# A change to a kernel

A Trainium2 kernel in Tile for eight cores. Each change is traced through the code before it is run; then its result is given, and at the end why.

## The inputs

From the reference program:

~~~python
D_MODEL = 1024
BATCH = 1
SEQ = 256
DEPTH = 1
N_HEADS = 8
HEAD_DIM = 128
ATTN_WIDTH = N_HEADS * HEAD_DIM
CONV_WIDTH = 1024
CONV_K = 3
MOBA_BLOCK = 256
MOBA_TOPK = 3
Q_CHUNK = 8
N_BUCKETS = 32
MAX_DISTANCE = 128
EPS = 1e-6
IN_WIDTHS = (ATTN_WIDTH, ATTN_WIDTH, ATTN_WIDTH, ATTN_WIDTH,
             CONV_WIDTH, CONV_WIDTH, CONV_WIDTH, CONV_WIDTH,
             D_MODEL, D_MODEL)
IN_COLS = sum(IN_WIDTHS)
IN_OFFSETS = tuple(int(o) for o in np.cumsum(IN_WIDTHS)[:-1])
kernel_name = "moba_shortconv_gated_hybrid_layer"
_drawn_inputs = setup_float32
def setup_float32(seed: int = 0) -> dict:
    key = jax.random.key(0)
    ks = jax.random.split(key, 13)
    nrm = jax.random.normal
    f32 = jnp.float32
    return {
        "x": nrm(ks[0], (BATCH, SEQ, D_MODEL), f32),
        "c": nrm(ks[1], (BATCH, D_MODEL), f32),
        "norm_g": 1.0 + 0.05 * nrm(ks[2], (DEPTH, D_MODEL), f32),
        "w_ada": 0.5 * D_MODEL ** -0.5 * nrm(ks[3], (DEPTH, D_MODEL, 3 * D_MODEL), f32),
        "b_ada": 0.1 * nrm(ks[4], (DEPTH, 3 * D_MODEL), f32),
        "w_in": D_MODEL ** -0.5 * nrm(ks[5], (DEPTH, D_MODEL, IN_COLS), f32),
        "conv_w": CONV_K ** -0.5 * nrm(ks[6], (DEPTH, CONV_K, CONV_WIDTH), f32),
        "w_o_attn": ATTN_WIDTH ** -0.5 * nrm(ks[7], (DEPTH, ATTN_WIDTH, D_MODEL), f32),
        "w_o_conv": CONV_WIDTH ** -0.5 * nrm(ks[8], (DEPTH, CONV_WIDTH, D_MODEL), f32),
        "w_out": D_MODEL ** -0.5 * nrm(ks[9], (DEPTH, D_MODEL, D_MODEL), f32),
        "rel_bias": 0.5 * nrm(ks[10], (N_BUCKETS, N_HEADS), f32),
        "final_g": 1.0 + 0.05 * nrm(ks[11], (D_MODEL,), f32),
    }
def setup_float32(seed=0):
    import zlib
    import numpy as np
    out = dict(_drawn_inputs(seed))
    spreads = {}
    factors = {'norm_g': 3.329, 'rel_bias': 4.818}
    for name, (base, spread) in spreads.items():
        noise = np.random.default_rng([zlib.crc32(name.encode()), seed]).standard_normal(out[name].shape)
        drawn = base * np.exp(spread * noise) if base else spread * noise
        out[name] = __import__('jax').numpy.asarray(drawn.astype(out[name].dtype))
    for name, factor in factors.items():
        out[name] = (out[name] * factor).astype(out[name].dtype)
    return out
def setup_inputs():
    return {k: jnp.asarray(v).astype(jnp.bfloat16) for k, v in setup_float32(0).items()}
~~~

## The kernel

This version passes the check below.

~~~python
import math
from contextlib import ExitStack
import ml_dtypes
import numpy as np
from concourse import bass, mybir
BF = mybir.dt.bfloat16
F32 = mybir.dt.float32
ALU = mybir.AluOpType
ACT = mybir.ActivationFunctionType
AX = mybir.AxisListType
MESH = ("core_a", "core_b", "hbm")
PAIR = ("core_a", "core_b")
MASK = -1.0e30
def input_shard_spec():
    return {
        "x": (None, MESH, None),
        "c": (None, MESH),
        "w_ada": (None, MESH, None),
        "conv_w": (None, None, PAIR),
        "w_o_attn": (None, PAIR, None),
        "w_o_conv": (None, PAIR, None),
        "w_out": (None, None, MESH),
        "rel_bias": (None, PAIR),
        "final_g": (MESH,),
    }
def _buckets(n):
    n = np.asarray(n)
    nf = np.maximum(n, 1).astype(np.float32)
    large = 16 + (np.log(nf / np.float32(16)) / np.float32(math.log(8.0)) * np.float32(16)).astype(np.int32)
    return np.where(n < 16, n, np.minimum(large, 31))
def _bucket_table():
    t = np.zeros((2, 33, 384), np.float32)
    for j in range(256):
        t[0, int(_buckets(255 - j)), j] = 1.0
    t[0, 32, 256:] = MASK
    t[1, 32, :] = MASK
    t[1, 32, 255] = 0.0
    return t.reshape(66, 384).astype(ml_dtypes.bfloat16)
def _role_table():
    t = np.zeros((2, 128, 4), np.float32)
    t[0, :, 0:3] = (1.0, 0.0, 128 ** -0.5)
    t[1, :, 0:3] = (0.0, 1.0, 1.0)
    return t.reshape(256, 4)
def _after(tc, later, earlier, why):
    tc.add_manual_dep(
        later.ins,
        earlier.ins.name,
        mybir.DependencyInfo(mybir.DependencyClass.Sync, mybir.DependencyReason.DATA),
        reason=why,
    )
def kernel(tc, ins, outs):
    nc = tc.nc
    out = outs[0]
    V, S, G, T, SY = nc.vector, nc.scalar, nc.gpsimd, nc.tensor, nc.sync
    x, c, norm_g, w_ada, b_ada, w_in = (ins[k] for k in ("x", "c", "norm_g", "w_ada", "b_ada", "w_in"))
    conv_w, w_oa, w_oc, w_out = (ins[k] for k in ("conv_w", "w_o_attn", "w_o_conv", "w_out"))
    rel_bias, final_g = ins["rel_bias"], ins["final_g"]
    oh_d = nc.inline_tensor(_bucket_table(), name="oh_tab")
    role_d = nc.inline_tensor(_role_table(), name="role_tab")
    groups = [list(range(8))]
    with (
        tc.sbuf_pool(name="sb", bufs=1) as sb,
        tc.psum_pool(name="ps", bufs=1) as ps,
    ):
        def bank(shape, dt, name):
            return ps.tile(shape, dt, name=name, tag="bank", bufs=8)
        def tile(shape, dt, name):
            return sb.tile(shape, dt, name=name)
        modp = tile([128, 16], F32, "modp")
        mod_all = tile([128, 8, 16], F32, "mod_all")
        gatep = tile([128, 8], F32, "gatep")
        gate_all = tile([128, 8, 8], F32, "gate_all")
        g_own = [tile([128, 2, 128], BF, f"g_own{t}") for t in range(2)]
        yp = tile([128, 2, 8, 128], BF, "yp")
        y_all = [tile([128, 8, 128], BF, f"y_all{t}") for t in range(2)]
        m_own = [tile([128, 128], BF, f"m_own{t}") for t in range(2)]
        m_all = [tile([128, 8, 128], BF, f"m_all{t}") for t in range(2)]
        z_own = [tile([128, 128], BF, f"z_own{t}") for t in range(2)]
        z_all = [tile([128, 8, 128], BF, f"z_all{t}") for t in range(2)]
        sq = [tile([128, 1], F32, f"sq{t}") for t in range(2)]
        sq_all = [tile([128, 8, 1], F32, f"sq_all{t}") for t in range(2)]
        xs = [tile([128, 128], BF, f"xs{i}") for i in range(2)]
        xa = [tile([128, 8, 128], BF, f"xa{i}") for i in range(2)]
        x32 = tile([32, 8, 128], BF, "x32")
        xo = tile([32, 8, 128], BF, "xo")
        shared = [t[:] for t in (mod_all, gate_all, *xa, xo, *y_all, *m_all, *z_all, *sq_all)]
        with tc.manual_schedule():
            S.preload_act_table_set("natural_log_exp_and_others")
            pida = S.partition_id()
            oh = tile([33, 384], BF, "oh")
            S.dma_start(out=oh[:], in_=oh_d[bass.ds((pida & 1) * 33, 33), :])
            rel = tile([33, 2], BF, "rel")
            V.memset(rel[:], 1.0)
            S.dma_start(out=rel[0:32, :], in_=rel_bias[:, :])
            ngr = tile([8, 128], BF, "ngr")
            S.dma_start(out=ngr[:], in_=norm_g[0].rearrange("(k p) -> k p", p=128))
            role = tile([128, 4], F32, "role")
            S.dma_start(out=role[:], in_=role_d[bass.ds((pida & 1) * 128, 128), :])
            ones = tile([128, 224], BF, "ones")
            V.memset(ones[:], 1.0)
            warm = tile([128, 512], BF, "warm")
            V.memset(warm[:], 0.0)
            wada = tile([128, 3072], BF, "wada")
            x16 = tile([128, 256], BF, "x16")
            SY.dma_start(out=x16[:], in_=x[0].rearrange("r (q f) -> (r q) f", q=4))
            SY.dma_start(out=wada[:, 0:1024], in_=w_ada[0][:, 0:1024])
            SY.dma_start(out=wada[:, 1024:2048], in_=w_ada[0][:, 1024:2048])
            ccol = tile([128, 1], BF, "ccol")
            G.dma_start(out=ccol[:], in_=c[0].unsqueeze(1))
            brow = tile([16, 128], BF, "brow")
            G.dma_start(out=brow[:], in_=b_ada[0][0:2048].rearrange("(k p) -> k p", p=128))
            stack = ExitStack()
            cc = stack.enter_context(tc.collective(replica_groups=groups, shared_outs=shared, sems=10))
            ident = tile([128, 128], BF, "ident")
            G.affine_select(
                out=ident[:], in_=ones[:, 0:128], pattern=[[-1, 128]], compare_op=ALU.is_equal, fill=0.0,
                base=0, channel_multiplier=1,
            )
            blk = tile([128, 32], F32, "blk")
            G.affine_select(
                out=blk[:], in_=ones[:, 0:32], pattern=[[-4, 32]], compare_op=ALU.is_ge, fill=0.0,
                base=0, channel_multiplier=1,
            )
            G.affine_select(
                out=blk[:], in_=blk[:], pattern=[[4, 32]], compare_op=ALU.is_ge, fill=0.0,
                base=3, channel_multiplier=-1,
            )
            eps = tile([128, 1], F32, "eps")
            V.memset(eps[:], 1e-6)
            def send(i, dst, src):
                cc.remote_dma_broadcast_einops(dst[:], src[:], remote_sem=cc.sems[i], repeat="R p f -> S p R f")
            def recv(i, dst):
                cc.wait_inc(cc.sems[i], 16, acquire=[dst[:]])
            pid = SY.partition_id()
            w_v = w_in[0].rearrange("(k p) n -> p k n", p=128)
            w4 = [tile([128, 8, 256], BF, f"w4_{i}") for i in range(4)]
            def load4(i, ks=slice(0, 8)):
                par = pid & 1
                off = (par * 5120, par * 5120 + 1024, par * 2048 + 2048, par * 4096 + 3072)[i]
                return SY.dma_start(out=w4[i][:, ks, :], in_=w_v[:, ks, bass.ds(off + (pid >> 1) * 256, 256)])
            load4(0)
            junk = tile([128, 512], BF, "junk")
            ms = tile([128, 1], F32, "ms")
            V.tensor_tensor_reduce(
                out=junk[:, 0:256], in0=x16[:], in1=x16[:], scale=1.0 / 1024.0, scalar=0.25e-6,
                op0=ALU.mult, op1=ALU.add, accum_out=ms[:],
            )
            pwarm = bank([128, 512], F32, "pwarm")
            def spin(n):
                T.matmul(pwarm[:, 0:n], lhsT=warm[:, 0:128], rhs=warm[:, 0:n], start=True, stop=True)
            for _ in range(4):
                spin(512)
            px = bank([128, 2, 128], BF, "px")
            for j in range(2):
                T.transpose(px[:, j, :], x16[:, j * 128 : (j + 1) * 128], ident[:])
            spin(256)
            pss = bank([128, 32], F32, "pss")
            T.matmul(pss[:], lhsT=ms[:].to_broadcast([128, 128]), rhs=blk[:], start=True, stop=True)
            e = tile([128, 1], F32, "e")
            S.activation(e[:], ccol[:], ACT.Exp, scale=-1.0)
            var = tile([128, 32], F32, "var")
            S.activation(var[:], pss[:], ACT.Ln)
            rs = tile([128, 32], F32, "rs")
            S.activation(rs[:], var[:], ACT.Exp, scale=-0.5)
            S.preload_act_table_set("exp_and_others")
            sc = tile([128, 1], BF, "sc")
            V.tensor_scalar(out=e[:], in0=e[:], scalar1=1.0, scalar2=None, op0=ALU.add)
            V.reciprocal(e[:], e[:])
            V.tensor_tensor(out=sc[:], in0=ccol[:], in1=e[:], op=ALU.mult)
            pm = bank([128, 16], F32, "pm")
            def cols(lo, n):
                for b in range(lo, lo + n):
                    T.matmul(pm[:, b : b + 1], lhsT=wada[:, b * 128 : (b + 1) * 128], rhs=sc[:], start=True, stop=True)
            spin(512)
            spin(512)
            pb = bank([128, 16], BF, "pb")
            T.transpose(pb[:], brow[:], ident[0:16, 0:16])
            cols(0, 8)
            cols(8, 8)
            b8 = tile([128, 16], F32, "b8")
            for i in range(2):
                V.tensor_tensor(
                    out=xs[i][:].rearrange("p (q c r) -> p q c r", q=2, c=2),
                    in0=px[:].rearrange("p c (r q) -> p q c r", q=4)[:, 2 * i : 2 * i + 2],
                    in1=rs[:].unsqueeze(1).unsqueeze(1).to_broadcast([128, 2, 2, 32]), op=ALU.mult,
                )
            V.tensor_scalar(out=b8[:], in0=pb[:], scalar1=0.125, scalar2=None, op0=ALU.mult)
            i_mod = V.scalar_tensor_tensor(out=modp[:], in0=pm[:], scalar=1.0, in1=b8[:], op0=ALU.mult, op1=ALU.add)
            send(8, xa[0], xs[0])
            send(0, mod_all, modp)
            send(9, xa[1], xs[1])
            recv(0, mod_all)
            for i in range(2):
                recv(8 + i, xa[i])
            rev = tile([128, 128], BF, "rev")
            G.affine_select(
                out=rev[:], in_=ones[:, 0:128], pattern=[[1, 128]], compare_op=ALU.is_equal, fill=0.0,
                base=-127, channel_multiplier=1,
            )
            sel = tile([32, 224], BF, "sel")
            G.affine_select(
                out=sel[:], in_=ones[0:32, :], pattern=[[-1, 224]], compare_op=ALU.is_equal, fill=0.0,
                base=96, channel_multiplier=1,
            )
            u = [tile([128, 258], BF, f"u{h}") for h in range(2)]
            for h in range(2):
                G.memset(u[h][:, 0:2], 0.0)
            pidv = V.partition_id()
            spin(512)
            spin(512)
            png = bank([128, 8], BF, "png")
            T.transpose(png[:], ngr[:], ident[0:8, 0:8])
            erow = tile([2, 384], BF, "erow")
            _after(tc, load4(1, slice(0, 4)), i_mod, "keep the first exchanges ahead of the weight stream")
            load4(1, slice(4, 8))
            rows = tile([14, 128], BF, "rows")
            SY.dma_start(out=rows[0:6, :], in_=conv_w[0].rearrange("j (h p) -> (j h) p", p=128))
            SY.dma_start(out=rows[6:14, :], in_=b_ada[0][2048:3072].rearrange("(k p) -> k p", p=128))
            load4(3)
            toep = tile([128, 2, 256], BF, "toep")
            pe2 = bank([2, 384], F32, "pe2")
            T.matmul(pe2[:], lhsT=rel[:], rhs=oh[:], start=True, stop=True)
            S.copy(erow[:], pe2[:])
            for _ in range(3):
                spin(512)
            ng = tile([128, 8], F32, "ng")
            V.tensor_copy(out=ng[:], in_=png[:])
            mods = tile([128, 16], F32, "mods")
            V.tensor_reduce(out=mods[:], in_=mod_all[:].rearrange("p r b -> p b r"), axis=AX.X, op=ALU.add)
            gs = tile([128, 8], F32, "gs")
            V.scalar_tensor_tensor(out=gs[:], in0=mods[:, 8:16], scalar=1.0, in1=ng[:], op0=ALU.add, op1=ALU.mult)
            hT = [tile([128, 256], BF, f"hT{k}") for k in range(8)]
            def modulate(k):
                src = xa[k // 4][:, :, (k % 4) * 32 : (k % 4 + 1) * 32]
                dst = hT[k][:].rearrange("p (R r) -> p R r", r=32)
                if k % 4 != 1:
                    V.tensor_scalar(
                        out=dst, in0=src, scalar1=gs[:, k : k + 1], scalar2=mods[:, k : k + 1], op0=ALU.mult, op1=ALU.add
                    )
                else:
                    S.activation(dst, src, ACT.Identity, scale=gs[:, k : k + 1], bias=mods[:, k : k + 1])
            for k in range(8):
                modulate(k)
            def proj(i, h, p=None, ks=range(8)):
                p = p or bank([128, 256], F32, f"pj{i}{h}")
                for k in ks:
                    T.matmul(
                        p[:], lhsT=w4[i][:, k, h * 128 : (h + 1) * 128], rhs=hT[k][:], start=(k == 0), stop=(k == 7)
                    )
                return p
            qT = [tile([128, 256], BF, f"qT{h}") for h in range(2)]
            kT = [tile([128, 256], BF, f"kT{h}") for h in range(2)]
            y0 = tile([128, 256], BF, "y0")
            pq = [bank([128, 256], F32, f"pq{h}") for h in range(2)]
            for k in range(8):
                for h in range(2):
                    proj(0, h, pq[h], (k,))
            for h in range(2):
                er = erow[h : h + 1, :]
                SY.dma_start(out=toep[:, h, :], in_=bass.AP(er.tensor, er.offset, [list(er.ap[0]), [1, 128], [1, 256]]))
            load4(2)
            SY.dma_start(out=x32[:], in_=x[0].rearrange("r (S f) -> r S f", f=128))
            SY.dma_start(out=wada[:, 2048:3072], in_=w_ada[0][:, 2048:3072])
            wm = [tile([128, 8, 128], BF, f"wm{i}") for i in range(2)]
            def load_m(i):
                SY.dma_start(out=wm[i][:], in_=w_v[:, :, bass.ds(pid * 128 + 8192 + i * 1024, 128)])
            wo = tile([128, 2, 1024], BF, "wo")
            with tc.If((pid & 1) == 0) as cmp:
                SY.dma_start(out=wo[:], in_=w_oa[0].rearrange("(h p) n -> p h n", p=128))
            with cmp.Else():
                SY.dma_start(out=wo[:], in_=w_oc[0].rearrange("(h p) n -> p h n", p=128))
            load_m(0)
            load_m(1)
            wout = tile([128, 8, 128], BF, "wout")
            SY.dma_start(out=wout[:], in_=w_out[0].rearrange("(k p) n -> p k n", p=128))
            fg = tile([128, 128], BF, "fg")
            SY.dma_start(out=fg[:], in_=final_g[:].unsqueeze(0).to_broadcast([128, 128]))
            for h in range(2):
                S.activation(qT[h][:], pq[h][:], ACT.Copy, scale=role[:, 2:3])
            p = proj(1, 0)
            prr = bank([128, 14], BF, "prr")
            T.transpose(prr[:], rows[:], ident[0:14, 0:14])
            V.tensor_copy(out=kT[0][:], in_=p[:])
            V.tensor_tensor(out=u[0][:, 2:258], in0=qT[0][:], in1=kT[0][:], op=ALU.mult)
            rt = tile([128, 14], F32, "rt")
            V.tensor_copy(out=rt[:], in_=prr[:])
            taps = tile([128, 6], F32, "taps")
            V.tensor_scalar(out=taps[:], in0=rt[:, 0:6], scalar1=role[:, 1:2], scalar2=None, op0=ALU.mult)
            dg = tile([128, 3, 128], BF, "dg")
            for j in range(3):
                G.tensor_scalar(
                    out=dg[:, j, :], in0=ident[:], scalar1=taps[:, 2 * j + 1 : 2 * j + 2], scalar2=None, op0=ALU.mult
                )
            S.activation(y0[:], u[0][:, 2:258], ACT.Identity, scale=taps[:, 4:5], bias=role[:, 0:1])
            p = proj(1, 1)
            V.tensor_copy(out=kT[1][:], in_=p[:])
            V.tensor_tensor(out=u[1][:, 2:258], in0=qT[1][:], in1=kT[1][:], op=ALU.mult)
            def tap(j):
                V.scalar_tensor_tensor(
                    out=y0[:], in0=u[0][:, j : j + 256], scalar=taps[:, 2 * j : 2 * j + 1], in1=y0[:],
                    op0=ALU.mult, op1=ALU.add,
                )
            tap(1)
            pg = [bank([128, 256], F32, f"pg{h}") for h in range(2)]
            proj(3, 0, pg[0], range(0, 4))
            nmax = [tile([128, 1], F32, f"nmax{j}") for j in range(4)]
            ssum = [tile([128, 2], F32, f"ssum{h}") for h in range(2)]
            dp = tile([128, 4, 128], BF, "dp")
            pp = [tile([128, 384], BF, f"pp{h}") for h in range(2)]
            seg = ((0, 128), (128, 384))
            for h in range(2):
                for t in range(2):
                    a, b = seg[t]
                    w = b - a
                    j = 2 * h + t
                    pl = bank([128, 256], F32, f"pl{j}")
                    T.matmul(pl[:, 0:w], lhsT=qT[h][:, t * 128 : (t + 1) * 128], rhs=kT[h][:, 0:w], start=True, stop=False)
                    T.matmul(pl[:, 0:w], lhsT=rev[:], rhs=toep[:, h, 256 - w : 256], start=False, stop=True)
                    V.tensor_reduce(out=nmax[j][:], in_=pl[:, 0:w], axis=AX.X, op=ALU.max, negate=True)
                    S.activation(
                        pp[h][:, a:b], pl[:, 0:w], ACT.Exp, bias=nmax[j][:], accum_out=ssum[h][:, t : t + 1]
                    )
            proj(3, 0, pg[0], range(4, 8))
            proj(3, 1, pg[1])
            tap(0)
            def norm(h):
                V.reciprocal(ssum[h][:], ssum[h][:])
                for t in range(2):
                    V.tensor_scalar(
                        out=dp[:, 2 * h + t, :], in0=ident[:], scalar1=ssum[h][:, t : t + 1], scalar2=None, op0=ALU.mult
                    )
            tg = [tile([128, 256], BF, f"tg{h}") for h in range(2)]
            sg = tile([128, 2, 256], BF, "sg")
            norm(0)
            for h in range(2):
                S.activation(tg[h][:], pg[h][:], ACT.Tanh, scale=0.5)
            norm(1)
            for h in range(2):
                V.scalar_tensor_tensor(out=sg[:, h, :], in0=tg[h][:], scalar=1.0, in1=pg[h][:], op0=ALU.add, op1=ALU.mult)
            V.tensor_tensor(out=sg[:, 0, :], in0=sg[:, 0, :], in1=y0[:], op=ALU.mult)
            vv = [tile([128, 256], BF, f"vv{t}") for t in range(2)]
            def values(t):
                pv = bank([128, 256], F32, f"pv{t}")
                for k in range(8):
                    T.matmul(
                        pv[:], lhsT=hT[k][:, t * 128 : (t + 1) * 128], rhs=w4[2][:, k, :], start=(k == 0), stop=(k == 7)
                    )
                S.copy(vv[t][:], pv[:])
            pT = [tile([128, 2, 128 * (t + 1)], BF, f"pT{t}") for t in range(2)]
            def weights(t):
                pt = bank([128, 2, 128 * (t + 1)], F32, f"pt{t}")
                for h in range(2):
                    for i in range(t + 1):
                        T.matmul(
                            pt[:, h, i * 128 : (i + 1) * 128], lhsT=pp[h][:, (t + i) * 128 : (t + i + 1) * 128],
                            rhs=dp[:, 2 * h + t, :], start=True, stop=True,
                        )
                S.copy(pT[t][:], pt[:])
            def mix(t):
                p = bank([128, 2, 128], F32, f"pa{t}")
                for h in range(2):
                    for i in range(t + 1):
                        T.matmul(
                            p[:, h, :], lhsT=vv[i][:, h * 128 : (h + 1) * 128], rhs=pT[t][:, h, i * 128 : (i + 1) * 128],
                            start=(i == 0), stop=(i == t),
                        )
                V.tensor_tensor(out=g_own[t][:], in0=p[:], in1=sg[:, :, t * 128 : (t + 1) * 128], op=ALU.mult)
            def project(t):
                for b in range(0, 8, 2):
                    p = bank([128, 2, 128], F32, f"yb{b}{t}")
                    for i in range(2):
                        for h in range(2):
                            T.matmul(
                                p[:, i, :], lhsT=wo[:, h, (b + i) * 128 : (b + i + 1) * 128], rhs=g_own[t][:, h, :],
                                start=(h == 0), stop=(h == 1),
                            )
                    if b % 4 == 0:
                        V.tensor_copy(out=yp[:, t, b : b + 2, :], in_=p[:])
                    else:
                        S.copy(yp[:, t, b : b + 2, :], p[:])
                cc.remote_dma_broadcast_einops(
                    y_all[t][:], yp[:, t], remote_sem=cc.sems[2 + t], rearrange="R p S f -> S p R f"
                )
            pmm = {}
            tm = [tile([128, 2, 128], BF, f"tm{t}") for t in range(2)]
            def mproj(t, i):
                pmm[t, i] = bank([128, 128], F32, f"pmm{t}{i}")
                for k in range(8):
                    T.matmul(
                        pmm[t, i][:], lhsT=wm[i][:, k, :], rhs=hT[k][:, t * 128 : (t + 1) * 128],
                        start=(k == 0), stop=(k == 7),
                    )
            def gate(t, i):
                return S.activation(tm[t][:, i, :], pmm[t, i][:], ACT.Tanh, scale=0.5)
            values(0)
            weights(0)
            weights(1)
            pc = bank([128, 256], F32, "pc")
            for j in range(3):
                T.matmul(pc[:], lhsT=dg[:, j, :], rhs=u[1][:, j : j + 256], start=(j == 0), stop=(j == 2))
            V.scalar_tensor_tensor(
                out=sg[:, 1, :], in0=pc[:], scalar=role[:, 0:1], in1=sg[:, 1, :], op0=ALU.add, op1=ALU.mult
            )
            mix(0)
            values(1)
            pgt = bank([128, 8], F32, "pgt")
            for b in range(8):
                o = 2048 + b * 128
                T.matmul(pgt[:, b : b + 1], lhsT=wada[:, o : o + 128], rhs=sc[:], start=True, stop=True)
            gb8 = tile([128, 8], F32, "gb8")
            V.tensor_scalar(out=gb8[:], in0=rt[:, 6:14], scalar1=0.25 * 0.125, scalar2=None, op0=ALU.mult)
            V.scalar_tensor_tensor(out=gatep[:], in0=pgt[:], scalar=0.25, in1=gb8[:], op0=ALU.mult, op1=ALU.add)
            cc.remote_dma_broadcast_einops(xo[:], x32[:], remote_sem=cc.sems[1], rearrange="R p S f -> S p R f")
            send(1, gate_all, gatep)
            cc.wait_inc(cc.sems[1], 32, acquire=[gate_all[:], xo[:]])
            project(0)
            mix(1)
            mproj(0, 0)
            gcf = tile([128, 1], F32, "gcf")
            V.tensor_reduce(
                out=gcf[:], in_=gate_all[:].rearrange("p r b -> p b r")[:, bass.ds(pidv, 1), :], axis=AX.X, op=ALU.add
            )
            gcol = tile([128, 1], BF, "gcol")
            V.tensor_copy(out=gcol[:], in_=gcf[:])
            project(1)
            pgb = bank([128, 128], F32, "pgb")
            T.matmul(pgb[:], lhsT=gcol[:].to_broadcast([128, 128]), rhs=ident[:], start=True, stop=True)
            wog = tile([128, 8, 128], BF, "wog")
            gb = tile([128, 128], BF, "gb")
            V.tensor_copy(out=gb[:], in_=pgb[:])
            V.tensor_tensor(out=wog[:], in0=wout[:], in1=gb[:].unsqueeze(1).to_broadcast([128, 8, 128]), op=ALU.mult)
            recv(2, y_all[0])
            recv(3, y_all[1])
            mproj(0, 1)
            gate(0, 0)
            gate(0, 1)
            def merge(t):
                mm = tile([128, 2, 128], BF, f"mm{t}")
                for o in range(2):
                    py = bank([128, 128], F32, f"py{t}{o}")
                    for j in range(4):
                        T.matmul(py[:], lhsT=ident[:], rhs=y_all[t][:, 2 * j + o, :], start=(j == 0), stop=(j == 3))
                    V.scalar_tensor_tensor(
                        out=mm[:, o, :], in0=tm[t][:, o, :], scalar=1.0, in1=py[:], op0=ALU.add, op1=ALU.mult
                    )
                V.tensor_tensor(out=m_own[t][:], in0=mm[:, 0, :], in1=mm[:, 1, :], op=ALU.add)
                send(4 + t, m_all[t], m_own[t])
            merge(0)
            mproj(1, 0)
            gate(1, 0)
            mproj(1, 1)
            i_tm = gate(1, 1)
            _after(tc, S.preload_act_table(ACT.Sqrt), i_tm, "table for the final norm")
            merge(1)
            for t in range(2):
                recv(4 + t, m_all[t])
            for t in range(2):
                p = bank([128, 128], F32, f"pz{t}")
                for i in range(4):
                    T.matmul(
                        p[:], lhsT=sel[:, 96 - 32 * i : 224 - 32 * i], rhs=xo[:, 4 * t + i, :], start=(i == 0), stop=False
                    )
                for k in range(8):
                    T.matmul(p[:], lhsT=m_all[t][:, k, :], rhs=wog[:, k, :], start=False, stop=(k == 7))
                V.tensor_tensor(out=z_own[t][:], in0=p[:], in1=fg[:], op=ALU.mult)
                send(6 + t, z_all[t], z_own[t])
                S.activation(junk[:, 0:128], p[:], ACT.Square, scale=1.0 / 32.0, accum_out=sq[t][:])
                send(6 + t, sq_all[t], sq[t])
            for t in range(2):
                cc.wait_inc(cc.sems[6 + t], 32, acquire=[z_all[t][:], sq_all[t][:]])
            out_v = out[0].rearrange("(t p) (r f) -> p t r f", p=128, f=128)
            fs = [tile([128, 1], F32, f"fs{t}") for t in range(2)]
            ob = [tile([128, 8, 128], BF, f"ob{t}") for t in range(2)]
            for t in range(2):
                V.tensor_reduce(out=fs[t][:], in_=sq_all[t][:, :, 0], axis=AX.X, op=ALU.add)
                S.activation(fs[t][:], fs[t][:], ACT.Sqrt, bias=eps[:])
                V.reciprocal(fs[t][:], fs[t][:])
                for i in range(t + 1):
                    n = 8 // (t + 1)
                    rs_ = slice(i * n, (i + 1) * n)
                    V.tensor_scalar(
                        out=ob[t][:, rs_], in0=z_all[t][:, rs_], scalar1=fs[t][:], scalar2=None, op0=ALU.mult
                    )
                    (SY, S)[i].dma_start(out=out_v[:, t, rs_], in_=ob[t][:, rs_])
            stack.close()
~~~

## The check

Each version is built for the chip and then run in the instruction-level simulator with its race detector on. The run must end, and the outputs must be finite and agree with the reference within bounds. A version can fail by a data race, a semaphore race, a deadlock, NaN or inf, wrong values, a read of memory that it has not written, or a refusal by the build. The simulator fills memory that was never written with NaN and refuses most reads of bytes that still belong to an earlier tile. Tile gives a tile its slot at its first write; tiles of one tag take their slots in the order in which the code first writes them, while other ready work may be reordered; a deadlock over slots is found when the kernel is built.

## Change 1, to the kernel above

~~~diff
--- before.py
+++ after.py
@@ -11,6 +11,7 @@
 MESH = ("core_a", "core_b", "hbm")
 PAIR = ("core_a", "core_b")
 MASK = -1.0e30
+CHUNKS = ((0, 128), (128, 64), (192, 64))
 def input_shard_spec():
     return {
         "x": (None, MESH, None),
@@ -71,14 +72,14 @@
         gatep = tile([128, 8], F32, "gatep")
         gate_all = tile([128, 8, 8], F32, "gate_all")
         g_own = [tile([128, 2, 128], BF, f"g_own{t}") for t in range(2)]
-        yp = tile([128, 2, 8, 128], BF, "yp")
-        y_all = [tile([128, 8, 128], BF, f"y_all{t}") for t in range(2)]
-        m_own = [tile([128, 128], BF, f"m_own{t}") for t in range(2)]
-        m_all = [tile([128, 8, 128], BF, f"m_all{t}") for t in range(2)]
-        z_own = [tile([128, 128], BF, f"z_own{t}") for t in range(2)]
-        z_all = [tile([128, 8, 128], BF, f"z_all{t}") for t in range(2)]
-        sq = [tile([128, 1], F32, f"sq{t}") for t in range(2)]
-        sq_all = [tile([128, 8, 1], F32, f"sq_all{t}") for t in range(2)]
+        yp = [tile([128, 8, n], BF, f"yp{i}") for i, (_, n) in enumerate(CHUNKS)]
+        y_all = [tile([128, 8, n], BF, f"y_all{i}") for i, (_, n) in enumerate(CHUNKS)]
+        m_own = [tile([128, n], BF, f"m_own{i}") for i, (_, n) in enumerate(CHUNKS)]
+        m_all = [tile([128, 8, n], BF, f"m_all{i}") for i, (_, n) in enumerate(CHUNKS)]
+        z_own = [tile([n, 128], BF, f"z_own{i}") for i, (_, n) in enumerate(CHUNKS)]
+        z_all = [tile([n, 8, 128], BF, f"z_all{i}") for i, (_, n) in enumerate(CHUNKS)]
+        sq = [tile([n, 1], F32, f"sq{i}") for i, (_, n) in enumerate(CHUNKS)]
+        sq_all = [tile([n, 8, 1], F32, f"sq_all{i}") for i, (_, n) in enumerate(CHUNKS)]
         xs = [tile([128, 128], BF, f"xs{i}") for i in range(2)]
         xa = [tile([128, 8, 128], BF, f"xa{i}") for i in range(2)]
         x32 = tile([32, 8, 128], BF, "x32")
@@ -110,7 +111,7 @@
             brow = tile([16, 128], BF, "brow")
             G.dma_start(out=brow[:], in_=b_ada[0][0:2048].rearrange("(k p) -> k p", p=128))
             stack = ExitStack()
-            cc = stack.enter_context(tc.collective(replica_groups=groups, shared_outs=shared, sems=10))
+            cc = stack.enter_context(tc.collective(replica_groups=groups, shared_outs=shared, sems=13))
             ident = tile([128, 128], BF, "ident")
             G.affine_select(
                 out=ident[:], in_=ones[:, 0:128], pattern=[[-1, 128]], compare_op=ALU.is_equal, fill=0.0,
@@ -186,12 +187,12 @@
                 )
             V.tensor_scalar(out=b8[:], in0=pb[:], scalar1=0.125, scalar2=None, op0=ALU.mult)
             i_mod = V.scalar_tensor_tensor(out=modp[:], in0=pm[:], scalar=1.0, in1=b8[:], op0=ALU.mult, op1=ALU.add)
-            send(8, xa[0], xs[0])
+            send(11, xa[0], xs[0])
             send(0, mod_all, modp)
-            send(9, xa[1], xs[1])
+            send(12, xa[1], xs[1])
             recv(0, mod_all)
             for i in range(2):
-                recv(8 + i, xa[i])
+                recv(11 + i, xa[i])
             rev = tile([128, 128], BF, "rev")
             G.affine_select(
                 out=rev[:], in_=ones[:, 0:128], pattern=[[1, 128]], compare_op=ALU.is_equal, fill=0.0,
@@ -213,9 +214,8 @@
             erow = tile([2, 384], BF, "erow")
             _after(tc, load4(1, slice(0, 4)), i_mod, "keep the first exchanges ahead of the weight stream")
             load4(1, slice(4, 8))
-            rows = tile([14, 128], BF, "rows")
-            SY.dma_start(out=rows[0:6, :], in_=conv_w[0].rearrange("j (h p) -> (j h) p", p=128))
-            SY.dma_start(out=rows[6:14, :], in_=b_ada[0][2048:3072].rearrange("(k p) -> k p", p=128))
+            rt = tile([128, 14], BF, "rt")
+            SY.dma_start(out=rt[:, 0:6].rearrange("p (j h) -> p j h", h=2), in_=conv_w[0].rearrange("j (h p) -> p j h", p=128))
             load4(3)
             toep = tile([128, 2, 256], BF, "toep")
             pe2 = bank([2, 384], F32, "pe2")
@@ -260,6 +260,7 @@
                 SY.dma_start(out=toep[:, h, :], in_=bass.AP(er.tensor, er.offset, [list(er.ap[0]), [1, 128], [1, 256]]))
             load4(2)
             SY.dma_start(out=x32[:], in_=x[0].rearrange("r (S f) -> r S f", f=128))
+            SY.dma_start(out=rt[:, 6:14], in_=b_ada[0][2048:3072].rearrange("(k p) -> p k", p=128))
             SY.dma_start(out=wada[:, 2048:3072], in_=w_ada[0][:, 2048:3072])
             wm = [tile([128, 8, 128], BF, f"wm{i}") for i in range(2)]
             def load_m(i):
@@ -277,24 +278,25 @@
             SY.dma_start(out=fg[:], in_=final_g[:].unsqueeze(0).to_broadcast([128, 128]))
             for h in range(2):
                 S.activation(qT[h][:], pq[h][:], ACT.Copy, scale=role[:, 2:3])
-            p = proj(1, 0)
-            prr = bank([128, 14], BF, "prr")
-            T.transpose(prr[:], rows[:], ident[0:14, 0:14])
-            V.tensor_copy(out=kT[0][:], in_=p[:])
-            V.tensor_tensor(out=u[0][:, 2:258], in0=qT[0][:], in1=kT[0][:], op=ALU.mult)
-            rt = tile([128, 14], F32, "rt")
-            V.tensor_copy(out=rt[:], in_=prr[:])
             taps = tile([128, 6], F32, "taps")
-            V.tensor_scalar(out=taps[:], in0=rt[:, 0:6], scalar1=role[:, 1:2], scalar2=None, op0=ALU.mult)
-            dg = tile([128, 3, 128], BF, "dg")
-            for j in range(3):
-                G.tensor_scalar(
-                    out=dg[:, j, :], in0=ident[:], scalar1=taps[:, 2 * j + 1 : 2 * j + 2], scalar2=None, op0=ALU.mult
+            y1 = tile([128, 256], BF, "y1")
+            for h in range(2):
+                p = proj(1, h)
+                if h == 0:
+                    V.tensor_scalar(out=taps[:], in0=rt[:, 0:6], scalar1=role[:, 1:2], scalar2=None, op0=ALU.mult)
+                V.tensor_copy(out=kT[h][:], in_=p[:])
+                V.tensor_tensor(out=u[h][:, 2:258], in0=qT[h][:], in1=kT[h][:], op=ALU.mult)
+                S.activation(
+                    (y0, y1)[h][:], u[h][:, 2:258], ACT.Identity, scale=taps[:, 4 + h : 5 + h], bias=role[:, 0:1]
                 )
-            S.activation(y0[:], u[0][:, 2:258], ACT.Identity, scale=taps[:, 4:5], bias=role[:, 0:1])
-            p = proj(1, 1)
-            V.tensor_copy(out=kT[1][:], in_=p[:])
-            V.tensor_tensor(out=u[1][:, 2:258], in0=qT[1][:], in1=kT[1][:], op=ALU.mult)
+            cv = [tile([128, 256], F32, f"cv{j}") for j in range(2)]
+            for j in range(2):
+                G.tensor_tensor(
+                    out=cv[j][:], in0=u[1][:, j : j + 256], in1=taps[:, 2 * j + 1 : 2 * j + 2].to_broadcast([128, 256]),
+                    op=ALU.mult,
+                )
+            G.tensor_tensor(out=cv[0][:], in0=cv[0][:], in1=cv[1][:], op=ALU.add)
+            G.tensor_tensor(out=y1[:], in0=y1[:], in1=cv[0][:], op=ALU.add)
             def tap(j):
                 V.scalar_tensor_tensor(
                     out=y0[:], in0=u[0][:, j : j + 256], scalar=taps[:, 2 * j : 2 * j + 1], in1=y0[:],
@@ -337,7 +339,8 @@
             norm(1)
             for h in range(2):
                 V.scalar_tensor_tensor(out=sg[:, h, :], in0=tg[h][:], scalar=1.0, in1=pg[h][:], op0=ALU.add, op1=ALU.mult)
-            V.tensor_tensor(out=sg[:, 0, :], in0=sg[:, 0, :], in1=y0[:], op=ALU.mult)
+            for h, y in enumerate((y0, y1)):
+                V.tensor_tensor(out=sg[:, h, :], in0=sg[:, h, :], in1=y[:], op=ALU.mult)
             vv = [tile([128, 256], BF, f"vv{t}") for t in range(2)]
             def values(t):
                 pv = bank([128, 256], F32, f"pv{t}")
@@ -364,23 +367,31 @@
                             p[:, h, :], lhsT=vv[i][:, h * 128 : (h + 1) * 128], rhs=pT[t][:, h, i * 128 : (i + 1) * 128],
                             start=(i == 0), stop=(i == t),
                         )
-                V.tensor_tensor(out=g_own[t][:], in0=p[:], in1=sg[:, :, t * 128 : (t + 1) * 128], op=ALU.mult)
-            def project(t):
+                for lo, n in CHUNKS:
+                    if lo // 128 == t:
+                        o = lo % 128
+                        V.tensor_tensor(
+                            out=g_own[t][:, :, o : o + n], in0=p[:, :, o : o + n], in1=sg[:, :, lo : lo + n], op=ALU.mult
+                        )
+            def project(c):
+                lo, n = CHUNKS[c]
+                g = g_own[lo // 128][:, :, lo % 128 : lo % 128 + n]
                 for b in range(0, 8, 2):
-                    p = bank([128, 2, 128], F32, f"yb{b}{t}")
+                    p = bank([128, 2, n], F32, f"yb{b}{c}")
                     for i in range(2):
                         for h in range(2):
                             T.matmul(
-                                p[:, i, :], lhsT=wo[:, h, (b + i) * 128 : (b + i + 1) * 128], rhs=g_own[t][:, h, :],
+                                p[:, i, :], lhsT=wo[:, h, (b + i) * 128 : (b + i + 1) * 128], rhs=g[:, h, :],
                                 start=(h == 0), stop=(h == 1),
                             )
                     if b % 4 == 0:
-                        V.tensor_copy(out=yp[:, t, b : b + 2, :], in_=p[:])
+                        V.tensor_copy(out=yp[c][:, b : b + 2, :], in_=p[:])
                     else:
-                        S.copy(yp[:, t, b : b + 2, :], p[:])
+                        S.copy(yp[c][:, b : b + 2, :], p[:])
                 cc.remote_dma_broadcast_einops(
-                    y_all[t][:], yp[:, t], remote_sem=cc.sems[2 + t], rearrange="R p S f -> S p R f"
+                    y_all[c][:], yp[c][:], remote_sem=cc.sems[2 + c], rearrange="R p S f -> S p R f"
                 )
+                recv(2 + c, y_all[c])
             pmm = {}
             tm = [tile([128, 2, 128], BF, f"tm{t}") for t in range(2)]
             def mproj(t, i):
@@ -395,14 +406,12 @@
             values(0)
             weights(0)
             weights(1)
-            pc = bank([128, 256], F32, "pc")
-            for j in range(3):
-                T.matmul(pc[:], lhsT=dg[:, j, :], rhs=u[1][:, j : j + 256], start=(j == 0), stop=(j == 2))
-            V.scalar_tensor_tensor(
-                out=sg[:, 1, :], in0=pc[:], scalar=role[:, 0:1], in1=sg[:, 1, :], op0=ALU.add, op1=ALU.mult
-            )
             mix(0)
             values(1)
+            project(0)
+            mix(1)
+            mproj(0, 0)
+            gate(0, 0)
             pgt = bank([128, 8], F32, "pgt")
             for b in range(8):
                 o = 2048 + b * 128
@@ -413,73 +422,64 @@
             cc.remote_dma_broadcast_einops(xo[:], x32[:], remote_sem=cc.sems[1], rearrange="R p S f -> S p R f")
             send(1, gate_all, gatep)
             cc.wait_inc(cc.sems[1], 32, acquire=[gate_all[:], xo[:]])
-            project(0)
-            mix(1)
-            mproj(0, 0)
+            project(1)
+            project(2)
             gcf = tile([128, 1], F32, "gcf")
             V.tensor_reduce(
                 out=gcf[:], in_=gate_all[:].rearrange("p r b -> p b r")[:, bass.ds(pidv, 1), :], axis=AX.X, op=ALU.add
             )
             gcol = tile([128, 1], BF, "gcol")
             V.tensor_copy(out=gcol[:], in_=gcf[:])
-            project(1)
             pgb = bank([128, 128], F32, "pgb")
+            mproj(0, 1)
+            gate(0, 1)
             T.matmul(pgb[:], lhsT=gcol[:].to_broadcast([128, 128]), rhs=ident[:], start=True, stop=True)
+            gb = tile([128, 128], BF, "gb")
+            S.copy(gb[:], pgb[:])
             wog = tile([128, 8, 128], BF, "wog")
-            gb = tile([128, 128], BF, "gb")
-            V.tensor_copy(out=gb[:], in_=pgb[:])
+            def merge(c):
+                lo, n = CHUNKS[c]
+                t, q = lo // 128, slice(lo % 128, lo % 128 + n)
+                mm = tile([128, 2, n], BF, f"mm{c}")
+                for o in range(2):
+                    py = bank([128, n], F32, f"py{c}{o}")
+                    for j in range(4):
+                        T.matmul(py[:], lhsT=ident[:], rhs=y_all[c][:, 2 * j + o, :], start=(j == 0), stop=(j == 3))
+                    V.scalar_tensor_tensor(
+                        out=mm[:, o, :], in0=tm[t][:, o, q], scalar=1.0, in1=py[:], op0=ALU.add, op1=ALU.mult
+                    )
+                V.tensor_tensor(out=m_own[c][:], in0=mm[:, 0, :], in1=mm[:, 1, :], op=ALU.add)
+                send(5 + c, m_all[c], m_own[c])
+                recv(5 + c, m_all[c])
+            merge(0)
             V.tensor_tensor(out=wog[:], in0=wout[:], in1=gb[:].unsqueeze(1).to_broadcast([128, 8, 128]), op=ALU.mult)
-            recv(2, y_all[0])
-            recv(3, y_all[1])
-            mproj(0, 1)
-            gate(0, 0)
-            gate(0, 1)
-            def merge(t):
-                mm = tile([128, 2, 128], BF, f"mm{t}")
-                for o in range(2):
-                    py = bank([128, 128], F32, f"py{t}{o}")
-                    for j in range(4):
-                        T.matmul(py[:], lhsT=ident[:], rhs=y_all[t][:, 2 * j + o, :], start=(j == 0), stop=(j == 3))
-                    V.scalar_tensor_tensor(
-                        out=mm[:, o, :], in0=tm[t][:, o, :], scalar=1.0, in1=py[:], op0=ALU.add, op1=ALU.mult
-                    )
-                V.tensor_tensor(out=m_own[t][:], in0=mm[:, 0, :], in1=mm[:, 1, :], op=ALU.add)
-                send(4 + t, m_all[t], m_own[t])
-            merge(0)
             mproj(1, 0)
             gate(1, 0)
             mproj(1, 1)
             i_tm = gate(1, 1)
             _after(tc, S.preload_act_table(ACT.Sqrt), i_tm, "table for the final norm")
             merge(1)
-            for t in range(2):
-                recv(4 + t, m_all[t])
-            for t in range(2):
-                p = bank([128, 128], F32, f"pz{t}")
-                for i in range(4):
+            merge(2)
+            for c, (lo, n) in enumerate(CHUNKS):
+                p = bank([n, 128], F32, f"pz{c}")
+                for i in range(n // 32):
                     T.matmul(
-                        p[:], lhsT=sel[:, 96 - 32 * i : 224 - 32 * i], rhs=xo[:, 4 * t + i, :], start=(i == 0), stop=False
+                        p[:], lhsT=sel[:, 96 - 32 * i : 96 - 32 * i + n], rhs=xo[:, lo // 32 + i, :],
+                        start=(i == 0), stop=False,
                     )
                 for k in range(8):
-                    T.matmul(p[:], lhsT=m_all[t][:, k, :], rhs=wog[:, k, :], start=False, stop=(k == 7))
-                V.tensor_tensor(out=z_own[t][:], in0=p[:], in1=fg[:], op=ALU.mult)
-                send(6 + t, z_all[t], z_own[t])
-                S.activation(junk[:, 0:128], p[:], ACT.Square, scale=1.0 / 32.0, accum_out=sq[t][:])
-                send(6 + t, sq_all[t], sq[t])
-            for t in range(2):
-                cc.wait_inc(cc.sems[6 + t], 32, acquire=[z_all[t][:], sq_all[t][:]])
-            out_v = out[0].rearrange("(t p) (r f) -> p t r f", p=128, f=128)
-            fs = [tile([128, 1], F32, f"fs{t}") for t in range(2)]
-            ob = [tile([128, 8, 128], BF, f"ob{t}") for t in range(2)]
-            for t in range(2):
-                V.tensor_reduce(out=fs[t][:], in_=sq_all[t][:, :, 0], axis=AX.X, op=ALU.add)
-                S.activation(fs[t][:], fs[t][:], ACT.Sqrt, bias=eps[:])
-                V.reciprocal(fs[t][:], fs[t][:])
-                for i in range(t + 1):
-                    n = 8 // (t + 1)
-                    rs_ = slice(i * n, (i + 1) * n)
-                    V.tensor_scalar(
-                        out=ob[t][:, rs_], in0=z_all[t][:, rs_], scalar1=fs[t][:], scalar2=None, op0=ALU.mult
-                    )
-                    (SY, S)[i].dma_start(out=out_v[:, t, rs_], in_=ob[t][:, rs_])
+                    T.matmul(p[:], lhsT=m_all[c][:, k, :], rhs=wog[:, k, :], start=False, stop=(k == 7))
+                V.tensor_tensor(out=z_own[c][:], in0=p[:], in1=fg[0:n, :], op=ALU.mult)
+                send(8 + c, z_all[c], z_own[c])
+                S.activation(junk[0:n, 0:128], p[:], ACT.Square, scale=1.0 / 32.0, accum_out=sq[c][:])
+                send(8 + c, sq_all[c], sq[c])
+                cc.wait_inc(cc.sems[8 + c], 32, acquire=[z_all[c][:], sq_all[c][:]])
+            fs = [tile([n, 1], F32, f"fs{c}") for c, (_, n) in enumerate(CHUNKS)]
+            ob = [tile([n, 8, 128], BF, f"ob{c}") for c, (_, n) in enumerate(CHUNKS)]
+            for c, (lo, n) in enumerate(CHUNKS):
+                V.tensor_reduce(out=fs[c][:], in_=sq_all[c][:, :, 0], axis=AX.X, op=ALU.add)
+                S.activation(fs[c][:], fs[c][:], ACT.Sqrt, bias=eps[0:n, :])
+                V.reciprocal(fs[c][:], fs[c][:])
+                V.tensor_scalar(out=ob[c][:], in0=z_all[c][:], scalar1=fs[c][:], scalar2=None, op0=ALU.mult)
+                SY.dma_start(out=out[0][lo : lo + n].rearrange("p (r f) -> p r f", f=128), in_=ob[c][:])
             stack.close()
~~~

### Trace

1. Hunks in order.
- `CHUNKS` = (0,128), (128,64), (192,64): token chunks.
- `yp`, `y_all`, `m_own`, `m_all`, `z_own`, `z_all`, `sq`, `sq_all` become three tiles each; the z and sq tiles have n partitions.
- `sems=10` becomes `sems=13`.
- The `xa` exchanges move from semaphores 8, 9 to 11, 12.
- `rows` goes; `rt` becomes bf16 [128,14], columns 0:6 filled by a DMA from `conv_w` with `"j (h p) -> p j h"`.
- A second DMA fills `rt[:, 6:14]` from `b_ada` with `"(k p) -> p k"`.
- `prr`, its transpose and `dg` go; `y1`, `cv[0..1]` and four GpSimd `tensor_tensor` appear.
- `sg[:, h]` is multiplied by `y0` and `y1`.
- `mix` writes `g_own` per chunk; `project(c)` uses banks [128,2,n], semaphore 2+c, and its own `recv`.
- Bank `pc` goes; `project(0)`, `mix(1)`, `mproj(0, 0)`, `gate(0, 0)` move ahead of `pgt`.
- `project(1)`, `project(2)`, `merge(c)` on semaphore 5+c, the final loop on 8+c, output DMA per chunk.

2. First `rt` DMA. `conv_w` is sharded on its last axis over `PAIR`; the old rearrange to six rows of 128 gives a local `conv_w[0]` of [3,256]. Element (p,j,h) sits at j·256 + h·128 + p. The source pattern is p: step 1 × 128, j: step 256 × 3, h: step 128 × 2. Is the last dim contiguous? No: h steps 128 elements. The destination (p,j,h) has steps row, 2, 1. Each run that is contiguous on both sides is one bf16 element, 2 bytes: 128 × 6 = 768 runs. The removed DMA read runs of 128 elements (256 bytes) and left the transposition to `T.transpose(prr[:], rows[:], ...)`.

3. Second `rt` DMA. `b_ada[0][2048:3072]` as `p k`: element (p,k) at 2048 + k·128 + p; p step 1, k step 128 × 8. Again the last dim is strided: 1024 runs of 2 bytes. The Trainium skill, "DMA: Bandwidth & Descriptors", says a strided last dim lowers to one descriptor per element and tells the author to rearrange so that the last dim is contiguous; it also warns against transposing by a plain DMA with a rearranged pattern. Counts per engine: 128 partitions give k = 16, so 768/16 + 1 = 49 and 1024/16 + 1 = 65, far below 65,535, so no hang from the count. Neither call carries `transpose=True` or any other argument. Every other DRAM load in the passing kernel has a last dim of unit step, or, for `ccol`, of count 1. These two are the first that transpose element by element. The checks inside `dma_start` are not printed, and the Trainium skill does not say in words that the build rejects the form; what the printed lines show is a breach of its stated rule, met while the kernel is being traced.

4. Layout, supposing the DMAs build. Column j·2+h of `rt` holds tap j, half h, equal to the old row index `(j h)`. `taps[:, 4 + h]` is tap 2. Both sides are bf16, so no cast is asked of the SP queue. `taps` reads `rt[:, 0:6]`, `gb8` reads `rt[:, 6:14]`; both DMAs stand earlier in the code. bf16 in, fp32 out on VectorE is a stream conversion; the old fp32 `rt` held the same bf16 values.

5. New convolution for half 1. Old: `sg1 *= pc + role0` with pc = Σ tap_j · `u[1][:, j:j+256]`. New: `y1` = `u[1][:, 2:258]`·tap2 + role0 from ScalarE; `cv[0]` = `u[1][:, 0:256]`·`taps[:, 1:2]`; `cv[1]` = `u[1][:, 1:257]`·`taps[:, 3:4]`; summed into `y1`. Same sum. `u[h][:, 0:2]` is written by `G.memset`, 2:258 by the VectorE multiply. On attention cores role1 = 0 gives taps 0 and `y1` = 1. All GpSimd operands (`u`, `taps`, `cv`, `y1`) are SBUF, and each instruction keeps every partition in place, so no Q7 core reads another's partitions. `y1` now rounds twice to bf16, like `y0`. The dtype mix bf16 × fp32 broadcast on GpSimd is new; the Trainium skill does not say whether it builds, a second and later build risk.

6. Semaphores. 0: `mod_all`, wait 16. 1: two sends, wait 32. 2,3,4: `project` c = 0,1,2, one send, wait 16 each. 5,6,7: `merge`. 8,9,10: two sends each, wait 32. 11,12: `xa`. Thirteen indices, each waited once for its full total; `sems=13` matches. The removed `recv(2..3)` and `recv(4 + t)` reappear inside `project` and `merge`. Each `recv` follows the core's own send, and all cores run the same order, so no send depends on a later wait.

7. `mix` and `project` indices. t=0: chunk (0,128), o=0, `sg[:, :, 0:128]`. t=1: (128,64) gives o=0, `g_own[1][:, :, 0:64]`, `sg` 128:192; (192,64) gives o=64, `g_own[1][:, :, 64:128]`, `sg` 192:256. `project(0)` follows `mix(0)`; `project(1)` and `project(2)` follow `mix(1)`. In a bank [128,2,64], group i=0 ends with `stop=(h == 1)` before i=1 starts, so the second `start` clears only a finished group's bits. b = 0,2,4,6 fills all eight slots of `yp[c]`.

8. Banks, tag `bank`, `bufs=8`. `pgb` is declared before `mproj(0, 1)` but takes its slot at the matmul after `gate(0, 1)`; `S.copy(gb[:], pgb[:])` frees it. Each `pmm` is now read by its `gate` directly afterwards, so `pmm[0, 0]` and `pmm[0, 1]` are held for less time than before. Removing `prr` and `pc` lowers the demand. Every bank's readers are written before any allocation eight later, so no slot cycle forms.

9. `merge`. c=0: t=0, q=0:128, needs `gate(0, 0)` and `gate(0, 1)`, both earlier. c=1: t=1, q=0:64; c=2: q=64:128; both after `gate(1, 1)`. `wog` is written after `merge(0)` and first read in the final loop, `gb` before it.

10. Final loop. `sel[p, col]` is 1 at col = 96+p. c=0: i=0..3 as before. c=1: n=64, i=0 slices 96:160, output column p; i=1 slices 64:128, column 32+p; `xo` slots 4, 5. c=2: slots 6, 7, tokens 192..255. `m_all[c][:, k, :]` is [128,64], output 64 partitions; `fg[0:n]`, `junk[0:n]`, `eps[0:n]` start at partition 0. Output rows 0:128, 128:192, 192:256 are covered once. The broadcasts of 64-partition `z_own` and `sq` are new; their implementation is not printed.

11. Weighing. Semaphores, banks, indices and arithmetic close in steps 4 to 10. What remains sits at build time and is independent of schedule. First in code order is the `conv_w` DMA into `rt[:, 0:6]`, a plain SP copy whose source last dim steps 128 elements, against the contiguity rule of step 3; the `b_ada` load repeats it. Later come the mixed-dtype GpSimd multiply and the 64-partition broadcasts. The forecast is a refusal at the first `rt` DMA; should the builder accept per-element descriptors, the version would probably pass.

Verdict before the run: the build refuses it (chance of passing: 33 in 100).

### Result

The version passed the check.

## Why change 1 passed

A near version read memory that it had not written, or went out of bounds:

~~~text
concourse.bass_interp.WorkerFailure: Worker process crashed during simulation: 1 (exit code 1), 2 (exit code 1), 3 (exit code 1), 4 (exit code 1), 5 (exit code 1), 6 (exit code 1), 7 (exit code 1), 8 (exit code 1)
Worker 1 raised RuntimeError: Attempt to read data for sbuf tensor taps_331 (id: 94) accessed memory that's uninitialized
(The other workers' errors are in this exception's `raised`, and on stderr.)
~~~

From that version to this one:

~~~diff
--- before.py
+++ after.py
@@ -283,5 +283,5 @@
             for h in range(2):
                 p = proj(1, h)
-                if h == 1:
+                if h == 0:
                     V.tensor_scalar(out=taps[:], in0=rt[:, 0:6], scalar1=role[:, 1:2], scalar2=None, op0=ALU.mult)
                 V.tensor_copy(out=kT[h][:], in_=p[:])
~~~

The tightest spot is the rewritten loop over `h`, where the write of `taps` now sits among its readers. The deciding rule, for most reads: a tile needs a writer earlier in the traced order than its first reader. In trip h = 0, `if h == 0:` issues `V.tensor_scalar(out=taps[:], in0=rt[:, 0:6], ...)`, which fills all six columns; then `S.activation(..., scale=taps[:, 4 + h : 5 + h], ...)` reads column 4. Trip h = 1 reads column 5, the `cv` loop columns 1 and 3, `tap(1)` column 2 and `tap(0)` column 0, all later.

With `if h == 1:` the activation of trip 0 has no earlier writer, and the write in trip 1 is ordered after that read. The message reports an uninitialized read of `taps_331`; it names no instruction, but that activation, on `taps[:, 4:5]`, is the only reader of `taps` that the code places ahead of the write. In the first kernel the `taps` write stood directly ahead of the `dg` loop and the `y0` activation.

The two strided `rt` loads (768 and 1024 two-byte runs), the mixed-dtype GpSimd multiply and the 64-partition broadcasts are all in this version; they built and gave accepted values in the simulator. Their behaviour on a chip is not run.

The trace in hindsight. Steps 3 and 11 went wrong. Step 3 called the strided `rt` loads "a breach of its stated rule", and step 11 forecast "a refusal at the first `rt` DMA". The Trainium skill, "DMA: Bandwidth & Descriptors", states that such a pattern lowers to one descriptor per element, and gives a rearranged-pattern transpose as 19× slower: advice on cost, not a prohibition. Step 3 itself noted that no refusal is stated and that 49 and 65 descriptors per engine lie far below 65,535, yet assumed a builder check. Its claim that every other DRAM load has a last dim of unit step, or of count 1 for `ccol`, is true (the `fg` load broadcasts only over partitions), but nothing shown makes that a build condition, so only the inference fails.

Steps 4 and 5 read `taps[:, 4 + h]` without placing its write; `if h == 0:` ahead of `S.activation` was never quoted. The counts in steps 2, 3, 6, 7 and 10 recount correctly. Step 5 miscounts once: `y1` rounds to bf16 twice, but `y0` rounds three times (the activation, `tap(1)` and `tap(0)`), so "like `y0`" is false.

To carry over. When straight-line code is folded into a loop with a one-time write under a condition, run the first trip by hand and confirm the write precedes the first read. A plain DMA with a strided last dim is a cost and descriptor-count question in the Trainium skill, and the skill's rule on it is not by itself grounds to forecast a refusal.
